# A change to a kernel

A Trainium2 kernel in Tile. Each change is traced through the code before it is run; then its result is given, and at the end why.

## The inputs

From the reference program:

~~~python
D_MODEL = 1024
BATCH = 1
SEQ = 512
DEPTH = 2
EPS = 1e-6
ROPE_THETA = 500000.0
Q_BLOCK = 128
D_FF = 2816
NEG_BIG = -1e30
FORCE_SCORE = 1e9
A_HEADS = 6
A_Q_RANK = 192
A_KV_RANK = 128
A_NOPE = 64
A_ROPE = 32
A_V = 64
B_HEADS = 6
B_KV_GROUPS = 2
B_HPG = B_HEADS // B_KV_GROUPS
B_DH = 64
B_ROT = B_DH // 4
CMP_LEN = 32
CMP_STRIDE = 16
SLC_LEN = 64
SLC_TOPN = 16
WINDOW = 512
C_HEADS = 4
C_DH = 32
C_ROT = C_DH // 4
MIX_WIDTH = A_HEADS * A_V + B_HEADS * B_DH + C_HEADS * 2 * C_DH
A_COLS = A_Q_RANK + A_KV_RANK + A_ROPE
B_COLS = B_HEADS * B_DH + 6 * B_KV_GROUPS * B_DH + 3 * B_HEADS
C_COLS = 3 * C_HEADS * 2 * C_DH
IN_COLS = A_COLS + B_COLS + C_COLS
kernel_name = 'hybrid_mla_nsa_diffattn_macaron'
~~~

The reference program's inputs, by name, type and shape:

~~~text
x: float32 [1, 512, 1024]
positions: int32 [1, 512]
ffn1_norm: float32 [2, 1024]
ffn1_wg: float32 [2, 1024, 2816]
ffn1_wu: float32 [2, 1024, 2816]
ffn1_wd: float32 [2, 2816, 1024]
mix_norm: float32 [2, 1024]
w_in: float32 [2, 1024, 2290]
mla_q_norm: float32 [2, 192]
mla_kv_norm: float32 [2, 128]
mla_w_uq: float32 [2, 192, 576]
mla_w_ukv: float32 [2, 128, 768]
nsa_pe_k: float32 [2, 32, 64]
nsa_pe_v: float32 [2, 32, 64]
nsa_phi_k1: float32 [2, 2048, 64]
nsa_phi_k2: float32 [2, 64, 64]
nsa_phi_v1: float32 [2, 2048, 64]
nsa_phi_v2: float32 [2, 64, 64]
diff_lq1: float32 [2, 32]
diff_lk1: float32 [2, 32]
diff_lq2: float32 [2, 32]
diff_lk2: float32 [2, 32]
diff_sub_norm: float32 [2, 64]
w_out: float32 [2, 1024, 1024]
ffn2_norm: float32 [2, 1024]
ffn2_wg: float32 [2, 1024, 2816]
ffn2_wu: float32 [2, 1024, 2816]
ffn2_wd: float32 [2, 2816, 1024]
final_norm: float32 [1024]
~~~

## The kernel

This version passes the check below.

~~~python
import math
from itertools import islice
from contextlib import ExitStack
import concourse.bass as bass
import concourse.tile as tile
from concourse import mybir
from concourse._compat import with_exitstack
F32 = mybir.dt.float32
F32R = mybir.dt.float32r
BF16 = mybir.dt.bfloat16
I32 = mybir.dt.int32
AF = mybir.ActivationFunctionType
ALU = mybir.AluOpType
AX = mybir.AxisListType
P = 128
T = 512
NT = T // P
D = 1024
KD = D // P
DFF = 2816
KF = DFF // P
L = 2
EPS = 1e-6
NB = 17
WPAD = 2 * (T + 32)
A_SCALE = 96.0 ** -0.5
B_SCALE = 64.0 ** -0.5
C_SCALE = 32.0 ** -0.5
INV_A = [float.fromhex(v) for v in (
    "0x1.0000000000000p+0", "0x1.c2ef780000000p-2", "0x1.8d27600000000p-3", "0x1.5dc95a0000000p-4",
    "0x1.3411900000000p-5", "0x1.0f53860000000p-6", "0x1.ddee9e0000000p-8", "0x1.a4ee400000000p-9",
    "0x1.72ba420000000p-10", "0x1.46831a0000000p-11", "0x1.1f91f00000000p-12", "0x1.fa8b860000000p-14",
    "0x1.be21880000000p-15", "0x1.88ec200000000p-16", "0x1.5a0f4e0000000p-17", "0x1.30c94e0000000p-18")]
INV_B = [float.fromhex(v) for v in (
    "0x1.0000000000000p+0", "0x1.8d27600000000p-3", "0x1.3411900000000p-5", "0x1.ddee9e0000000p-8",
    "0x1.72ba420000000p-10", "0x1.1f91f00000000p-12", "0x1.be21880000000p-15", "0x1.5a0f4e0000000p-17")]
INV_C = [float.fromhex(v) for v in (
    "0x1.0000000000000p+0", "0x1.3411900000000p-5", "0x1.72ba420000000p-10", "0x1.be21880000000p-15")]
T_POS = [(0, 0), (1, 0), (2, 0), (1, 384)]
C_ID, C_ONE, C_BLK, C_MSK, C_CM, C_C01, C_FRQ, C_SGN, C_END = 0, 128, 256, 384, 512, 640, 768, 771, 774
@with_exitstack
def tile_hybrid_trunk(ctx: ExitStack, tc: tile.TileContext, I, out, dbg=None):
    nc = tc.nc
    pe, ve, sc, gp, sy = nc.tensor, nc.vector, nc.scalar, nc.gpsimd, nc.sync
    cp = ctx.enter_context(tc.tile_pool(name="cp", bufs=1))
    wp = ctx.enter_context(tc.tile_pool(name="wp", bufs=1))
    bp = ctx.enter_context(tc.tile_pool(name="bp", bufs=1))
    tp = ctx.enter_context(tc.tile_pool(name="tp", bufs=1))
    sp = ctx.enter_context(tc.tile_pool(name="sp", bufs=1))
    pp = ctx.enter_context(tc.tile_pool(name="pp", bufs=1, space=bass.MemoryType.PSUM))
    dp = ctx.enter_context(tc.tile_pool(name="dp", bufs=1, space=bass.MemoryType.DRAM))
    uid = [0]
    def nm(s):
        uid[0] += 1
        return f"{s}_{uid[0]}"
    BANKS = {"m": 3, "s": 2, "t": 2, "o": 1}
    ALL = "mstmstmo"
    turn = [0]
    def psum(tags, shape=(P, T)):
        turn[0] += 1
        tag = tags[turn[0] % len(tags)]
        return pp.tile(list(shape), F32, tag=tag, name=nm("ps" + tag), bufs=BANKS[tag])
    def btile(dt=F32R, shape=(P, 2, T)):
        return bp.tile(list(shape), dt, tag="b", name=nm("b"), bufs=NB)
    PAIRS = {"qk": 8, "pt": 4}
    def pair(tag, dt=F32R):
        return bp.tile([P, 2, T], dt, tag=tag, name=nm(tag), bufs=PAIRS[tag])
    def tmp(dt=F32, shape=(P, T)):
        return tp.tile(list(shape), dt, tag="t", name=nm("t"), bufs=6)
    def wide():
        return tp.tile([P, 1280], F32, tag="pn", name=nm("pn"), bufs=4)
    def two():
        w = wide()
        return w[:, 0:T], w[:, T:2 * T]
    def loaded(src):
        t = tp.tile([P, T], F32, tag="xin", name=nm("xin"), bufs=2)
        sy.dma_start(t, src)
        return t
    def small(shape, tag, dt=F32, bufs=2):
        return sp.tile(list(shape), dt, tag=tag, name=nm(tag), bufs=bufs)
    def f32(ap):
        return ap.bitcast(F32) if ap.dtype == F32R else ap
    def split(src, hi, lo, scale=None, eng=ve):
        if scale is None:
            sc.copy(hi, src)
            return eng.tensor_tensor(lo, src, f32(hi), op=ALU.subtract)
        sc.mul(hi, src, scale)
        return eng.scalar_tensor_tensor(lo, src, scale, f32(hi), op0=ALU.mult, op1=ALU.subtract)
    def weights(src, rows=P, cols=8 * P, eng=gp):
        raw = wp.tile([P, 8 * P], F32, tag="raw", name=nm("raw"), bufs=2)
        sy.dma_start(raw[:rows, :cols], src)
        hl = wp.tile([P, 2, WPAD], F32R, tag="whl", name=nm("whl"), bufs=3)
        split(raw[:rows, :cols], hl[:rows, 0, :cols], hl[:rows, 1, :cols], eng=eng)
        return hl
    def move(dst, src):
        return sy.dma_start(f32(dst), f32(src))
    PASS = ((0, 0), (0, 1), (1, 0))
    def mm3(ps, pairs, first=True, last=True):
        n = len(pairs)
        for k, (w, x) in enumerate(pairs):
            for j, (a, b) in enumerate(PASS):
                pe.matmul(ps, w(a), x(b), start=first and k == 0 and j == 0, stop=last and k == n - 1 and j == 2)
    def rsqrt(ps, mul, r):
        ms, y = tmp(), tmp()
        ve.tensor_scalar(ms, ps, mul, EPS, op0=ALU.mult, op1=ALU.add)
        sc.activation(y, ms, AF.Ln)
        sc.activation(y, y, AF.Exp, scale=-0.5)
        ve.scalar_tensor_tensor(r, y, -0.5, y, op0=ALU.mult, op1=ALU.mult)
        ve.tensor_tensor(r, r, ms, op=ALU.mult)
        ve.scalar_tensor_tensor(r, r, 1.5, y, op0=ALU.add, op1=ALU.mult)
        return r
    cst = cp.tile([P, C_END], F32, name="cst")
    sy.dma_start(cst, I["consts"])
    ident = cst[:, C_ID:C_ID + P]
    ones = cst[:, C_ONE:C_ONE + P]
    blk = cst[:, C_BLK:C_BLK + P]
    cmask = cst[:, C_CM:C_CM + P].rearrange("p (i c) -> p i c", i=NT)
    c01 = cst[:, C_C01:C_C01 + P].rearrange("p (i c) -> p i c", i=NT)
    idb = cp.tile([P, P], BF16, name="idb")
    mskb = cp.tile([P, P], BF16, name="mskb")
    gp.tensor_copy(idb, ident)
    gp.tensor_copy(mskb, cst[:, C_MSK:C_MSK + P])
    gains = cp.tile([P, 3 * L + 1, KD], F32, name="gains")
    sy.dma_start(gains, I["gains"])
    xs = [I["xT"]]
    class Normed:
        def __init__(self, gi, final=False):
            self.gi, self.final, self.hl, self.acc = gi, final, [], None
            if xs[-1] is not I["xT"] or gi:
                xs.append(dp.tile([P, KD, T], F32, name=nm("xs")))
            self.keep = xs[-1]
        def take(self, m, x):
            if self.keep is not I["xT"] and not self.final:
                sy.dma_start(self.keep[:, m], x)
            g = gains[:, self.gi, m:m + 1]
            if self.final:
                if m % 2 == 0:
                    self.pair = btile(F32)
                gp.tensor_scalar(self.pair[:, m % 2], x, g, None, op0=ALU.mult)
                self.hl.append(self.pair[:, m % 2])
            else:
                t = btile()
                split(x, t[:, 0], t[:, 1], g)
                self.hl.append(t)
            sq = tmp()
            sc.activation(sq, x, AF.Square)
            if self.acc is not None:
                gp.tensor_tensor(sq, sq, self.acc, op=ALU.add)
            self.acc = sq
            if m == KD - 1:
                self.sum = psum("o")
                pe.matmul(self.sum, ones, self.acc, start=True, stop=True)
    tabs = dp.tile([3, 2, P, T], F32, name="tabs")
    def rotary():
        pos_i = tmp(I32)
        sy.dma_start(pos_i, I["positions"].broadcast_to([P, T]))
        pos = tmp()
        ve.tensor_copy(pos, pos_i)
        c1 = 6.28125
        c2 = float.fromhex("0x1.fb4p-10")
        c3 = 2 * math.pi - c1 - c2
        for g in range(3):
            n, r = two()
            ve.tensor_scalar(r, pos, cst[:, C_FRQ + g:C_FRQ + g + 1], None, op0=ALU.mult)
            ve.tensor_scalar(n, r, 1.0 / (2 * math.pi), 12582912.0, op0=ALU.mult, op1=ALU.add)
            ve.tensor_scalar(n, n, -12582912.0, None, op0=ALU.add)
            for c in (c1, c2, c3):
                ve.scalar_tensor_tensor(r, n, -c, r, op0=ALU.mult, op1=ALU.add)
            ve.tensor_scalar(r, r, 3.1415925, -3.1415925, op0=ALU.min, op1=ALU.max)
            s, h = two()
            sc.activation(s, r, AF.Sin)
            sc.activation(h, r, AF.Sin, scale=0.5)
            ve.tensor_scalar(s, s, cst[:, C_SGN + g:C_SGN + g + 1], None, op0=ALU.mult)
            ve.tensor_tensor(h, h, h, op=ALU.mult)
            ve.tensor_scalar(h, h, -2.0, 1.0, op0=ALU.mult, op1=ALU.add)
            sy.dma_start(tabs[g, 0], h)
            sy.dma_start(tabs[g, 1], s)
    last_silu = [None]
    def ffn(l, xn, wgu, wd, nxt, hook=None):
        rs = None
        hs = []
        for f in range(KF):
            if f == 4 and hook:
                hook()
            pss = []
            for j in range(2):
                w = weights(wgu[l, f, j], eng=ve)
                pj = psum(ALL)
                mm3(pj, [((lambda a, k=k: w[:, a, k * P:(k + 1) * P]), (lambda b, k=k: xn.hl[k][:, b])) for k in range(KD)])
                pss.append(pj)
            if rs is None:
                rs = rsqrt(xn.sum, 1.0 / D, small([P, T], "rstd"))
            g, u = two()
            ve.tensor_tensor(g, pss[0], rs, op=ALU.mult)
            last_silu[0] = sc.activation(g, g, AF.Silu)
            ve.tensor_tensor(u, pss[1], rs, op=ALU.mult)
            gp.tensor_tensor(u, u, g, op=ALU.mult)
            ht = pair("qk") if f < 8 else pair("pt") if f < 12 else btile()
            split(u, ht[:, 0], ht[:, 1])
            hs.append(ht)
        for m in range(KD):
            py = psum(ALL)
            for c0 in range(0, KF, 8):
                n = min(8, KF - c0)
                w = weights(wd[l, m, :, c0 * P:(c0 + n) * P], cols=n * P, eng=ve)
                mm3(py, [((lambda a, k=k: w[:, a, k * P:(k + 1) * P]),
                          (lambda b, k=k: hs[c0 + k][:, b])) for k in range(n)],
                    first=c0 == 0, last=c0 + n == KF)
            x = loaded(xn.keep[:, m])
            xo = tmp()
            ve.scalar_tensor_tensor(xo, py, 0.5, x, op0=ALU.mult, op1=ALU.add)
            nxt.take(m, xo)
    SWAP16 = [(i + 16) % 32 for i in range(32)]
    SWAP8 = [i + 8 if i < 8 else i - 8 if i < 16 else i for i in range(32)]
    SWAP4 = [i + 4 if i < 4 else i - 4 if i < 8 else i for i in range(32)]
    def rope(src, cos, sin, swap, r0=0, r1=P):
        t, sw = tmp()[r0:r1], tmp()[r0:r1]
        ve.stream_shuffle(sw, src, swap)
        ve.tensor_tensor(t, src, cos[r0:r1], op=ALU.mult)
        gp.tensor_tensor(sw, sw, sin[r0:r1], op=ALU.mult)
        gp.tensor_tensor(t, t, sw, op=ALU.add)
        return t
    def tables(g, by):
        t = btile(F32)
        for j in range(2):
            gp.tensor_tensor(t[:, j], loaded(tabs[g, j]), by, op=ALU.mult)
        return t[:, 0], t[:, 1]
    def mm(*args, **kw):
        return tc.keep_in_program_order(pe.matmul(*args, **kw))
    def mm3y(ps, pairs):
        n = len(pairs)
        for k, (w, x) in enumerate(pairs):
            for j, (a, b) in enumerate(PASS):
                mm(ps, w(a), x(b), start=k == j == 0, stop=k == n - 1 and j == 2)
                yield
    def turn_tile(dst, src, idn):
        return tc.keep_in_program_order(pe.transpose(dst, src, idn))
    def scores(passes, out):
        w = wide()
        pn = [w[:, 0:128], w[:, 128:384], w[:, 384:768], w[:, 768:1280]]
        sm = small([P, NT], "sm", bufs=4)
        for i in range(NT):
            n = (i + 1) * P
            ps = psum("s")
            for j, (q, k) in enumerate(passes):
                mm(ps[:, :n], q[:, i * P:n], k[:, :n], start=j == 0, stop=False)
            mm(ps[:, n - P:n], idb, mskb, start=False, stop=True)
            nmx = small([P, 1], "nmx", bufs=8)
            ve.reduce_max(nmx, ps[:, :n], axis=AX.X, negate=True)
            sc.activation(pn[i], ps[:, :n], AF.Exp, bias=nmx, accum_out=sm[:, i:i + 1])
            if i == NT - 1:
                out += [pn, sm]
            yield
    def turned(pn, pt):
        for b in range(3):
            bank = psum("t")
            for j in range(NT):
                bb, c = T_POS[j]
                if bb != b:
                    continue
                for i in range(j, NT):
                    o = c + (i - j) * P
                    turn_tile(bank[:, o:o + P], pn[i][:, j * P:(j + 1) * P], ident)
            n = 2 * P if b == 2 else T
            t = pair("pt") if b < 2 else tp.tile([P, 2, 2 * P], F32R, tag="pt2", name=nm("pt2"), bufs=2)
            split(bank[:, :n], t[:, 0, :n], t[:, 1, :n])
            pt.append(t)
            yield
    def weigh(po, pt, v, first, last):
        for j in range(NT):
            b, c = T_POS[j]
            ph, pl = (pt[b][:, k, c:c + T - j * P] for k in range(2))
            mm(po[:, j * P:], v[:, j], ph, start=first and j == 0, stop=False, skip_group_check=True)
            mm(po[:64, j * P:], v[:, j, 0:64], pl, start=False, stop=last and j == NT - 1, skip_group_check=True)
            if j == 0:
                yield
        yield
    def fold(po, dst):
        sc.copy(dst, po[64:128])
        ve.tensor_tensor(dst, po[0:64], dst, op=ALU.add)
    def scale_rows(pn, f):
        for i in range(NT):
            if i < 2:
                sc.mul(pn[i], pn[i], f[:, i:i + 1])
            else:
                ve.tensor_scalar(pn[i], pn[i], f[:, i:i + 1], None, op0=ALU.mult)
    def period(front, back, items, order):
        n = sum(k for k, _ in items)
        queue = [g for _, g in items]
        done, dots = 0, 0
        def work(upto):
            nonlocal done
            while queue and done < upto:
                if next(queue[0], queue) is queue:
                    queue.pop(0)
                else:
                    done += 1
        total = order.count(".")
        for c in order:
            if c == ".":
                dots += 1
                work(n * dots / total)
            elif c == "f" and front:
                next(front, None)
            elif c == "b" and back:
                next(back, None)
        for g in (front, back):
            for _ in g or ():
                pass
        while queue:
            for _ in queue.pop(0):
                pass
    def mix(l, xn, nxt):
        xg = xn.hl
        with tc.issue_after(last_silu[0].ins):
            table_set = sc.preload_act_table_set("natural_log_exp_and_others")
        rs = []
        S = {}
        ot = [None] * 8
        def norm():
            with tc.issue_after(table_set.ins):
                rs.append(rsqrt(xn.sum, 1.0 / D, small([P, T], "rstd")))
            ps = psum("t")
            for i in range(NT):
                pe.transpose(ps[:, i * 32:(i + 1) * 32], rs[0][:32, i * P:(i + 1) * P], ident[:32, :32])
            rn = small([P, NT], "rn")
            ve.tensor_copy(rn, ps[:, :P].rearrange("p (i c) -> p i c", i=NT)[:, :, 0])
            rs.append(rn)
        def project(c, done):
            w = weights(I["w_in"][l, c])
            pj = psum("m")
            yield from mm3y(pj, [((lambda a, k=k: w[:, a, k * P:(k + 1) * P]), (lambda b, k=k: xg[k][:, b])) for k in range(KD)])
            done(pj)
        def project0(c, tags, done):
            w = weights(I["w_in"][l, c])
            pj = psum(tags)
            mm3(pj, [((lambda a, k=k: w[:, a, k * P:(k + 1) * P]), (lambda b, k=k: xg[k][:, b])) for k in range(KD)])
            if not rs:
                norm()
            done(pj)
        def scaled(pj, by):
            t = tmp()
            ve.tensor_tensor(t, pj, by, op=ALU.mult)
            return t
        def halves(t, scale=None):
            hl = btile()
            n = t.shape[0]
            split(t, hl[:n, 0], hl[:n, 1], scale)
            return hl
        def park(t):
            d = dp.tile([P] + list(t.shape[1:]), F32, name=nm("park"))
            sy.dma_start(d, f32(t))
            return d
        def values(w2, key):
            w = [weights(w2[l, p]) for p in range(2)]
            v = S[key] = [btile(shape=(P, NT, 2, P)) for _ in range(2)]
            for i in range(NT):
                if i % 2 == 0:
                    pj = psum("m")
                o = 2 * P * (i % 2)
                yield from mm3y(pj[:, o:o + 2 * P], [((lambda a, k=k: xg[k][:, a, i * P:(i + 1) * P]),
                                                      (lambda b, k=k: w[k // 4][:, b, k % 4 * 2 * P:(k % 4 + 1) * 2 * P])) for k in range(KD)])
                if i % 2:
                    for j in (i - 1, i):
                        for c in range(2):
                            src = pj[:, (j % 2 * 2 + c) * P:(j % 2 * 2 + c + 1) * P].rearrange("p (h d) -> p h d", h=2)
                            split(src, v[c][:, j, :, 0:64], v[c][:, j, :, 64:128], rs[1][:, j:j + 1])
        def gathered(po, n, s):
            if s == 0:
                S["of"] = tmp()
            fold(po, S["of"][64 * s:64 * s + 64])
            if s == 1:
                ot[n] = halves(S["of"])
        def c_init():
            S["tab"] = tables(2, rs[0])
            dl = small([P, 4, 32], "dl", bufs=1)
            sy.dma_start(dl, I["diff_l"][l:l + 1].broadcast_to([P, 4, 32]))
            dn = S["dn"] = small([P, 1], "dn")
            sy.dma_start(dn, I["sub_norm"][l])
            lam0 = 0.8 - 0.6 * math.exp(-0.3 * l)
            ve.tensor_tensor(dl[:, 0:2], dl[:, 0:2], dl[:, 2:4], op=ALU.mult)
            le = small([P, 2], "le")
            ve.reduce_sum(le, dl[:, 0:2], axis=AX.X)
            sc.activation(le, le, AF.Exp)
            nlam = S["nlam"] = small([P, 1], "nlam")
            ve.tensor_tensor(nlam, le[:, 1:2], le[:, 0:1], op=ALU.subtract)
            ve.tensor_scalar(nlam, nlam, -lam0, None, op0=ALU.add)
            ve.tensor_scalar(dn, dn, 1.0 - lam0, None, op0=ALU.mult)
        def c_done(c):
            def done(pj):
                if "tab" not in S:
                    c_init()
                S[c] = park(halves(rope(pj, *S["tab"], SWAP4), C_SCALE if c < 14 else None))
            return done
        def c_proj(c):
            project0(c, "mos", c_done(c))
        def c_load(h):
            a, s = h // 2, h % 2
            qk = S["cqk", h] = [pair("qk"), pair("qk")]
            for c in range(2):
                src = S[12 + 2 * c + a][64 * s:64 * s + 64].rearrange("(m r) j n -> j r m n", m=2)
                for j in range(3):
                    move(qk[c][32 * j:32 * j + 32], src[PASS[j][1 - c]])
        def c_front(h):
            qk = S["cqk", h]
            pns = []
            for m in range(2):
                o = []
                yield from scores([(qk[0][:96, m], qk[1][:96, m])], o)
                ve.reciprocal(o[1], o[1])
                pns.append(o)
            (p1, s1), (p2, s2) = pns
            ve.tensor_scalar(s2, s2, S["nlam"], None, op0=ALU.mult)
            for j in range(NT):
                sc.mul(p2[j], p2[j], s2[:, j:j + 1])
                ve.scalar_tensor_tensor(p1[j], p1[j], s1[:, j:j + 1], p2[j], op0=ALU.mult, op1=ALU.add)
            S["c", h] = p1
        def c_back(h):
            a, s = h // 2, h % 2
            pt = []
            yield from turned(S["c", h], pt)
            po = psum("o")
            yield from weigh(po, pt, S["cv"][a][:, :, s], True, True)
            if s == 0:
                S["of"] = tmp()
            fold(po, S["of"][64 * s:64 * s + 64])
            if s == 1:
                q = S["csq"] = tmp()
                S["cof"] = S["of"]
                sc.activation(q, S["of"], AF.Square)
        def c_norm(a):
            pj = psum("t")
            mm(pj, blk, S["csq"], start=True, stop=True)
            of = S["cof"]
            ve.tensor_tensor(of, of, rsqrt(pj, 1.0 / 64, tmp()), op=ALU.mult)
            ot[a] = park(halves(of, S["dn"]))
            yield
        def a_query0(pj):
            mg = S["mg"] = small([P, 3], "mg")
            sy.dma_start(mg, I["mla_g"][l])
            t = scaled(pj, rs[0])
            q = S["aq0"] = tmp()
            sc.activation(q, t, AF.Square)
            S["ca0"] = halves(t, mg[:, 0:1])
        def a_query1(pj):
            mg = S["mg"]
            t = S["at1"] = scaled(pj, rs[0])
            q = S["aq1"] = tmp()
            sc.activation(q[:64], t[:64], AF.Square)
            ca1 = S["ca1"] = halves(t[:64], mg[:64, 1:2])
            kp = rope(t[64:96], loaded(tabs[0, 0]), loaded(tabs[0, 1]), SWAP16, 64, 96)
            split(kp, ca1[64:96, 0], ca1[64:96, 1])
        def a_norm():
            pq = psum("t")
            mm(pq, ones, S["aq0"], start=True, stop=False)
            mm(pq, ones[:64], S["aq1"][:64], start=False, stop=True)
            rq = rsqrt(pq, 1.0 / 192, tmp())
            ta = S["ta"] = btile(F32)
            ve.tensor_scalar(ta[0:64, 0], rq[0:64], A_SCALE, None, op0=ALU.mult)
            for j in range(2):
                ve.scalar_tensor_tensor(ta[64:96, j], loaded(tabs[0, j])[64:96], A_SCALE, rq[64:96], op0=ALU.mult, op1=ALU.mult)
            yield
            gps = psum("t")
            for i in range(NT):
                turn_tile(gps[:, i * 32:(i + 1) * 32], S["at1"][96:128, i * P:(i + 1) * P], ident[96:128, 96:128])
            gate = S["gate"] = small([P, NT, 32], "gate", bufs=1)
            gf = gate.rearrange("p i c -> p (i c)")
            sc.activation(gf, gps[:, :P], AF.Exp, scale=-1.0)
            ve.tensor_scalar(gf, gf, 1.0, None, op0=ALU.add)
            ve.reciprocal(gf, gf)
            yield
        def a_latent0(pj):
            t = S["at2"] = scaled(pj, rs[0])
            q = S["aq2"] = tmp()
            sc.activation(q, t, AF.Square)
        def a_latent1():
            t = S["at2"]
            pk = psum("t")
            mm(pk, ones, S["aq2"], start=True, stop=True)
            rk = rsqrt(pk, 1.0 / P, tmp())
            ve.scalar_tensor_tensor(t, t, S["mg"][:, 2:3], rk, op0=ALU.mult, op1=ALU.mult)
            S["ca2"] = halves(t)
            yield
        def a_values(a):
            ca2 = S["ca2"]
            w = S["wa", a] = weights(I["w_a"][l, a], cols=640)
            pj = psum("m")
            for i in range(NT):
                yield from mm3y(pj[:, i * P:(i + 1) * P], [((lambda b: ca2[:, b, i * P:(i + 1) * P]), (lambda c: w[:, c, 384:512]))])
            v = S["av", a] = bp.tile([P, NT, 2, P], F32R, tag="qk", name=nm("qk"), bufs=PAIRS["qk"])
            p4 = pj.rearrange("p (i h d) -> p i h d", i=NT, h=2)
            split(p4, v[:, :, :, 0:64], v[:, :, :, 64:128])
        def a_keys(a):
            ca1, ca2, w = S["ca1"], S["ca2"], S["wa", a]
            pk = psum("m")
            yield from mm3y(pk, [((lambda c: w[:, c, 512:640]), (lambda b: ca2[:, b]))])
            for j in range(2):
                k = S["ak", 2 * a + j] = pair("qk")
                split(pk[64 * j:64 * j + 64], k[0:64, 0], k[0:64, 1])
                move(k[64:96], ca1[64:96])
        def a_query(h):
            a, s = h // 2, h % 2
            w, ca0, ca1, ta = S["wa", a], S["ca0"], S["ca1"], S["ta"]
            q = S["aq", h] = pair("qk")
            pj = psum("m")
            yield from mm3y(pj[:96], [((lambda c: w[:, c, 96 * s:96 * s + 96]), (lambda b: ca0[:, b])),
                                      ((lambda c: w[:64, c, 192 + 96 * s:192 + 96 * s + 96]), (lambda b: ca1[:64, b]))])
            t, sw = tmp(), tmp()
            ve.tensor_tensor(t[:96], pj[:96], ta[:96, 0], op=ALU.mult)
            ve.stream_shuffle(sw[64:96], pj[64:96], SWAP16)
            gp.tensor_tensor(sw[64:96], sw[64:96], ta[64:96, 1], op=ALU.mult)
            gp.tensor_tensor(t[64:96], t[64:96], sw[64:96], op=ALU.add)
            split(t[:96], q[:96, 0], q[:96, 1])
        def a_front(h):
            q, k = S["aq", h], S["ak", h]
            o = []
            yield from scores([(q[:96, b], k[:96, c]) for c, b in PASS], o)
            pn, sm = S["a", h] = o
            ve.reciprocal(sm, sm)
            scale_rows(pn, sm)
        def a_back(h):
            a, s = h // 2, h % 2
            pt = []
            yield from turned(S["a", h][0], pt)
            po = psum("o")
            yield from weigh(po, pt, S["av", a][:, :, s], True, True)
            gathered(po, 2 + a, s)
            if s == 1 and a < 2:
                ot[2 + a] = park(ot[2 + a])
        def b_rope(c):
            def done(pj):
                if "tabb" not in S:
                    S["tabb"] = tables(1, rs[0])
                S["b", c] = park(halves(rope(pj, *S["tabb"], SWAP8), B_SCALE if c < 6 else None))
            return project(c, done)
        def b_token():
            def done(pj):
                S["b", 9] = park(halves(scaled(pj, rs[0])))
            return project(9, done)
        def compress(n):
            d, phi, pe_t = (S["b", 8], I["phi_k1"], I["pe_k"]) if n == "k" else (S["b", 9], I["phi_v1"], I["pe_v"])
            pt = small([64, 32], "pe", bufs=1)
            sy.dma_start(pt, pe_t[l])
            ph = small([64, 2, 32], "peh", F32R, bufs=1)
            split(pt, ph[:, 0], ph[:, 1])
            xt = wp.tile([P, 2, WPAD], F32R, tag="whl", name=nm("whl"), bufs=3)
            k = xt.rearrange("p j (g n) -> p j g n", g=2)
            src = d.rearrange("(g d) j n -> d j g n", g=2)
            pb = ph.unsqueeze(2).broadcast_to([64, 2, 2, 32])
            for j in range(2):
                move(k[0:64, j, :, 0:T], src[:, j])
                move(k[64:128, j, :, 0:T - 8], src[:, j, :, 8:])
                move(k[0:64, j, :, T:], pb[:, j])
                move(k[64:128, j, :, T:T + 24], pb[:, j, :, 8:])
            xk = xt.rearrange("p j (g n b) -> p j g n b", g=2, b=16)
            w = weights(phi[l])
            pj = psum("m")
            p3 = pj[:, :68].rearrange("p (g n) -> p g n", g=2)
            yield from mm3y(p3, [((lambda a, b=b: w[:, a, b * P:(b + 1) * P]), (lambda a, b=b: xk[:, a, :, :, b])) for b in range(8)])
            y1 = small([64, 2, 34], "y1", bufs=1)
            sc.copy(y1, p3[64:128])
            bias = small([64, 1], "cb")
            ve.tensor_tensor(bias, p3[0:64, 0, 32:33], y1[:, 0, 33:34], op=ALU.add)
            z = small([64, 2, 32], "cz", bufs=1)
            gp.memset(z, 0.0)
            ve.scalar_tensor_tensor(z[:, :, 0:31], p3[0:64, :, 0:31], bias, y1[:, :, 1:32], op0=ALU.add, op1=ALU.add)
            e = small([64, 2, 32], "ce", bufs=1)
            sc.activation(e, z, AF.Exp, scale=-1.0)
            ve.tensor_scalar(e, e, 1.0, None, op0=ALU.add)
            ve.reciprocal(e, e)
            ve.tensor_tensor(z, z, e, op=ALU.mult)
            zh = S["z", n] = small([64, 2, 64], "czh", F32R)
            split(z.rearrange("p g c -> p (g c)"), zh[:, 0], zh[:, 1])
        def b_queries(i):
            q = pair("qk")
            src = S["b", 3 + i].rearrange("(s d) j n -> j d s n", s=2)
            for j in range(2):
                move(q[64 * j:64 * j + 64], src[j])
            S["q", 2 * i], S["q", 2 * i + 1] = q[:, 0], q[:, 1]
        def compressed0():
            zk, zv = S["z", "k"], S["z", "v"]
            p2h = weights(I["phi2"][l], 64, 192)
            pj = psum("m")
            yield from mm3y(pj[:, :64], [((lambda a: p2h[:64, a, 0:128]), (lambda b: zk[:, b]))])
            kc = S["kc"] = small([P, 2, 2, 32], "kc", F32R, bufs=1)
            split(pj[:, :64].rearrange("p (g c) -> p g c", g=2), kc[:, :, 0], kc[:, :, 1])
            pj = psum("m")
            for g in range(2):
                yield from mm3y(pj[:32, 64 * g:64 * g + 64], [((lambda a: zv[:, a, 32 * g:32 * g + 32]), (lambda b: p2h[:64, b, 128:192]))])
            vc = small([32, 2, P], "vc", F32R, bufs=1)
            split(pj[:32, :P].rearrange("p (g d) -> p g d", g=2), vc[:, :, 0:64], vc[:, :, 64:128])
            vca = S["vca"] = small([P, 6, P], "vca", F32R, bufs=1)
            gp.memset(f32(vca), 0.0)
            for h in range(6):
                r = 32 * (h % 4)
                move(vca[r:r + 32, h], vc[:, h // 3])
        def compressed1():
            kc = S["kc"]
            S["ct"] = []
            for i0 in (0, 2):
                t = tmp()
                S["ct"].append(t)
                t4 = t[:, :384].rearrange("p (i h c) -> p i h c", i=2, h=6)
                for i in range(2):
                    p4 = psum("m")[:, :384].rearrange("p (h b c) -> p h b c", h=6, b=2)
                    for h in range(6):
                        mm(p4[:, h], S["q", h][:, (i0 + i) * P:(i0 + i + 1) * P], kc[:, h // 3], start=True, stop=True)
                        yield
                    ve.tensor_tensor(t4[:, i], p4[:, :, 0], cmask[:, i0 + i].unsqueeze(1).broadcast_to([P, 6, 32]), op=ALU.add)
                    ve.tensor_tensor(t4[:, i], p4[:, :, 1], t4[:, i], op=ALU.add)
                mx = small([P, 2, 6], "cmx")
                ve.reduce_max(mx, t4, axis=AX.X)
                ve.tensor_tensor(t4, t4, mx.unsqueeze(3).broadcast_to([P, 2, 6, 32]), op=ALU.subtract)
                sc.activation(t[:, :384], t[:, :384], AF.Exp)
                ve.reduce_sum(mx, t4, axis=AX.X)
                ve.reciprocal(mx, mx)
                gc = S["gate"][:, i0:i0 + 2, 0:18].rearrange("p i (h b) -> p i h b", b=3)[:, :, :, 0]
                ve.tensor_tensor(mx, mx, gc, op=ALU.mult)
                gp.tensor_tensor(t4, t4, c01[:, i0:i0 + 2].unsqueeze(2).broadcast_to([P, 2, 6, 32]), op=ALU.mult)
                gp.tensor_tensor(t4, t4, mx.unsqueeze(3).broadcast_to([P, 2, 6, 32]), op=ALU.mult)
        def compressed2():
            pca = S["pca"] = [btile(), btile()]
            cb = [psum("t"), psum("t")]
            for i in range(NT):
                t, o, r = S["ct"][i // 2], i * P, i % 2 * 192
                turn_tile(cb[0][:, o:o + P], t[:, r:r + P], ident)
                turn_tile(cb[1][:64, o:o + P], t[:, r + P:r + 192], ident)
            split(cb[0], pca[0][:, 0], pca[0][:, 1])
            split(cb[1][:64], pca[1][:64, 0], pca[1][:64, 1])
            yield
        def b_keys(c, g):
            k = S["k", c, g] = btile()
            for d in range(2):
                S["last"] = move(k[64 * d:64 * d + 64], S["b", 6 + c][64 * g:64 * g + 64])
        def b_front(h, c):
            k = S["k", c, h // 3]
            o = []
            yield from scores([(S["q", h], k[:, j]) for j in range(2)], o)
            pn, sm = S["b", h, c] = o
            ve.reciprocal(sm, sm)
            ve.tensor_tensor(sm, sm, S["gate"][:, :, 3 * h + 1 + c], op=ALU.mult)
            scale_rows(pn, sm)
        def b_back(h, c):
            g, s = h // 3, h % 2
            pt = []
            yield from turned(S["b", h, c][0], pt)
            if c == 0:
                S["po"] = psum("o")
            po = S["po"]
            yield from weigh(po, pt, S["bv"][c][:, :, g], c == 0, False)
            if c == 1:
                n = P if h < 4 else 64
                pa, va = S["pca"][h // 4], S["vca"]
                mm(po, va[:n, h], pa[:n, 0], start=False, stop=False, skip_group_check=True)
                mm(po[:64], va[:n, h, 0:64], pa[:n, 1], start=False, stop=True, skip_group_check=True)
                gathered(po, 5 + h // 2, s)
        def out_init():
            S["x"] = []
            with tc.issue_after(S["last"].ins):
                for i in range(4):
                    t = btile()
                    move(t, ot[i])
                    ot[i] = t
                for m in range(0, KD, 2):
                    t = btile(F32)
                    sy.dma_start(t, xn.keep[:, m:m + 2])
                    S["x"] += [t[:, 0], t[:, 1]]
        def out_part(m, c0, tags="m"):
            x = S["x"]
            w = weights(I["w_out"][l, m, :, c0 * P:(c0 + 4) * P], cols=4 * P, eng=ve if c0 else gp)
            py = psum(tags)
            yield from mm3y(py, [((lambda a, k=k: w[:, a, k * P:(k + 1) * P]), (lambda b, k=k: ot[c0 + k][:, b])) for k in range(4)])
            ve.tensor_tensor(x[m], py, x[m], op=ALU.add)
            if c0:
                nxt.take(m, x[m])
        def do(f, *args):
            f(*args)
            return
            yield
        CP, AP, BP = "f.f..f.f.bf.bf.bf.bf.b...", "ff.b.f.b.f.b.b.b..", "ff.b.f.b.f.b.b.b."
        P1 = lambda c, done: (24, project(c, done))
        BR = lambda c: (24, b_rope(c))
        c_proj(12), c_proj(14)
        project0(0, "mos", a_query0), project0(1, "mos", a_query1)
        c_proj(13)
        c_load(0), c_load(1)
        AV, AK, AQ = (lambda a: (12, a_values(a))), (lambda a: (3, a_keys(a))), (lambda h: (6, a_query(h)))
        period(c_front(0), None, [P1(15, c_done(15)), (2, a_norm()), (96, values(I["w_vc"], "cv"))], CP)
        c_load(2)
        period(c_front(1), c_back(0), [P1(2, a_latent0), BR(8)], CP)
        c_load(3)
        period(c_front(2), c_back(1), [(1, a_latent1()), (24, b_token())], CP)
        period(c_front(3), c_back(2), [AV(0), AK(0), (1, c_norm(0)), AQ(0), BR(3), AQ(1)], CP)
        period(a_front(0), c_back(3), [BR(4), BR(5)], AP)
        period(a_front(1), a_back(0), [AV(1), AK(1), AQ(2), (1, c_norm(1)), (24, compress("k")), AQ(3)], AP)
        period(a_front(2), a_back(1), [BR(6), BR(7)], AP)
        V = values(I["w_vb"], "bv")
        period(a_front(3), a_back(2), [AV(2), AK(2), AQ(4), (24, compress("v")), AQ(5)], AP)
        for i in range(3):
            b_queries(i)
        b_keys(0, 0), b_keys(1, 0)
        period(a_front(4), a_back(3), [(48, islice(V, 48)), (9, compressed0())], AP)
        period(a_front(5), a_back(4), [(16, islice(V, 16)), (24, compressed1()), (32, V)], AP)
        out_init()
        n = [(h, c) for h in range(6) for c in range(2)]
        part = (st for m in range(KD) for st in out_part(m, 0))
        O = lambda k: (k, islice(part, k))
        period(b_front(0, 0), a_back(5), [O(8), (1, compressed2())], BP)
        for j in range(12):
            if j == 4:
                b_keys(0, 1), b_keys(1, 1)
            period(b_front(*n[j + 1]) if j < 11 else None, b_back(*n[j]), [O(8)], BP)
        for _ in part:
            pass
        for m in range(KD):
            for _ in out_part(m, 4, ALL):
                pass
    nx = Normed(0)
    for m in range(KD):
        nx.take(m, loaded(I["xT"][:, m]))
    for l in range(L):
        xn, nx = nx, Normed(3 * l + 1)
        ffn(l, xn, I["ffn1_gu"], I["ffn1_d"], nx, rotary if l == 0 else None)
        if dbg == "ffn1":
            break
        xn, nx = nx, Normed(3 * l + 2)
        mix(l, xn, nx)
        if dbg == "mix":
            break
        xn, nx = nx, Normed(3 * l + 3, l == L - 1)
        ffn(l, xn, I["ffn2_gu"], I["ffn2_d"], nx)
    if dbg:
        for m in range(KD):
            sy.dma_start(out[:, m], loaded(nx.keep[:, m]))
        return
    rs = rsqrt(nx.sum, 1.0 / D, small([P, T], "rstd"))
    for m in range(KD):
        o = tmp()
        (gp if m % 3 == 2 else ve).tensor_tensor(o, nx.hl[m], rs, op=ALU.mult)
        sy.dma_start(out[:, m], o)
def _consts():
    import numpy as np
    c = np.zeros((P, C_END), np.float32)
    i = np.arange(P)
    c[:, C_ID:C_ID + P] = np.eye(P)
    c[:, C_ONE:C_ONE + P] = 1.0
    c[:, C_BLK:C_BLK + P] = (i[:, None] // 64 == i[None, :] // 64)
    c[:, C_MSK:C_MSK + P] = np.where(i[None, :] > i[:, None], -1e30, 0.0)
    for t in range(NT):
        q = t * P + i[:, None]
        j = np.arange(32)[None, :]
        ok = (16 * j + 31 <= q) & (j < 31)
        c[:, C_CM + 32 * t:C_CM + 32 * t + 32] = np.where(ok, 0.0, -1e30)
        c[:, C_C01 + 32 * t:C_C01 + 32 * t + 32] = ok
    for g, (inv, per) in enumerate(((INV_A, 32), (INV_B, 64), (INV_C, 32))):
        n = len(inv)
        for p in range(P):
            r = p % per
            if r < 2 * n:
                c[p, C_FRQ + g] = inv[r % n]
                c[p, C_SGN + g] = -1.0 if r < n else 1.0
    return c
def _lay(inputs):
    import numpy as np
    v = {k: np.asarray(a) for k, a in inputs.items()}
    o = {"consts": _consts()}
    o["xT"] = v["x"][0].T.reshape(KD, P, T).transpose(1, 0, 2)
    o["positions"] = v["positions"]
    g = [v[n][l] for l in range(L) for n in ("ffn1_norm", "mix_norm", "ffn2_norm")] + [v["final_norm"]]
    o["gains"] = np.stack(g).reshape(3 * L + 1, KD, P).transpose(2, 0, 1)
    for f in ("ffn1", "ffn2"):
        w = np.stack([v[f + "_wg"], v[f + "_wu"]], 1)
        o[f + "_gu"] = w.reshape(L, 2, KD, P, KF, P).transpose(0, 4, 1, 3, 2, 5).reshape(L, KF, 2, P, KD * P)
        o[f + "_d"] = v[f + "_wd"].reshape(L, KF, P, KD, P).transpose(0, 3, 2, 1, 4).reshape(L, KD, P, KF * P)
    B, C = 352, 352 + 1170
    cols = list(range(0, 128)) + list(range(128, 192)) + list(range(320, 352))
    gates = list(range(B + 1152, B + 1170))
    wi = v["w_in"]
    pad = np.zeros((L, D, 14), np.float32)
    bq = list(range(B, B + 384))
    kv = B + 384
    part = {n: list(range(kv + 128 * j, kv + 128 * j + 128)) for j, n in enumerate(("kc", "vc", "ks", "vs", "kw", "vw"))}
    rest = list(range(192, 320)) + bq + part["ks"] + part["kw"] + part["kc"] + part["vc"] + part["vs"] + part["vw"] + list(range(C, C + 768))
    w = np.concatenate([wi[:, :, cols], wi[:, :, gates], pad, wi[:, :, rest]], 2)
    wk = w.reshape(L, 2, KD // 2, P, 18, P)
    o["w_in"] = w.reshape(L, KD, P, 18, P).transpose(0, 3, 2, 1, 4).reshape(L, 18, P, KD * P)[:, :16]
    for n, c in (("w_vb", 10), ("w_vc", 16)):
        o[n] = wk[:, :, :, :, c:c + 2].transpose(0, 1, 3, 2, 4, 5).reshape(L, 2, P, KD * P)
    zero = np.zeros((L, 64), np.float32)
    o["mla_g"] = np.stack([v["mla_q_norm"][:, :P], np.concatenate([v["mla_q_norm"][:, P:], zero], 1), v["mla_kv_norm"]], 2)
    uq = np.concatenate([v["mla_w_uq"], np.zeros((L, 64, 576), np.float32)], 1).reshape(L, 2, P, 3, 192)
    kvw = v["mla_w_ukv"].reshape(L, P, 3, 2, 2, 64)
    o["w_a"] = np.concatenate([uq[:, 0], uq[:, 1], kvw[:, :, :, :, 1].reshape(L, P, 3, P), kvw[:, :, :, :, 0].reshape(L, P, 3, P)],
                              3).transpose(0, 2, 1, 3)
    for n in "kv":
        ph = v[f"nsa_phi_{n}1"].reshape(L, 2, 2, 8, 64, 64)
        o[f"phi_{n}1"] = ph.transpose(0, 2, 4, 3, 1, 5).reshape(L, P, 8 * P)
        o[f"pe_{n}"] = v[f"nsa_pe_{n}"].transpose(0, 2, 1)
    o["phi2"] = np.concatenate([v["nsa_phi_k2"], v["nsa_phi_k2"], v["nsa_phi_v2"]], 2)
    o["diff_l"] = np.stack([v["diff_lq1"], v["diff_lq2"], v["diff_lk1"], v["diff_lk2"]], 1)
    o["sub_norm"] = np.concatenate([v["diff_sub_norm"], v["diff_sub_norm"]], 1)[:, :, None]
    rows = list(range(768, 1024)) + list(range(768))
    wo = v["w_out"][:, rows]
    o["w_out"] = wo.reshape(L, KD, P, KD, P).transpose(0, 3, 2, 1, 4).reshape(L, KD, P, KD * P)
    return {k: np.ascontiguousarray(a) for k, a in o.items()}
def kernel(**inputs):
    import numpy as _np
    import concourse.bacc as _bacc
    import concourse.tile as _tile
    from concourse import mybir as _mybir
    from concourse.bass_utils import run_bass_kernel_spmd as _run
    nc = _bacc.Bacc("TRN2", target_bir_lowering=False, num_devices=1)
    arrays, args = {}, {}
    for name, a in _lay(inputs).items():
        arrays[f"in_{name}_dram"] = a
        args[name] = nc.dram_tensor(f"in_{name}_dram", a.shape, _mybir.dt.from_np(a.dtype), kind="ExternalInput").ap()
    out = nc.dram_tensor("out_0_dram", (P, KD, T), F32, kind="ExternalOutput").ap()
    with _tile.TileContext(nc, schedule_with_timeline_sim=True) as tc:
        tile_hybrid_trunk(tc, args, out)
    r = _run(nc, [arrays], core_ids=[0])
    got = r.results[0]["out_0_dram"]
    return _np.ascontiguousarray(got.transpose(1, 0, 2).reshape(D, T).T[None])
~~~

## The check

Each version is built for the chip and then run in the instruction-level simulator with its race detector on. The run must end, and the outputs must be finite and agree with the reference within bounds. A version can fail by a data race, a semaphore race, a deadlock, NaN or inf, wrong values, a read of memory that it has not written, or a refusal by the build. The simulator fills memory that was never written with NaN and refuses most reads of bytes that still belong to an earlier tile. Tile gives a tile its slot at its first write; tiles of one tag take their slots in the order in which the code first writes them, while other ready work may be reordered; a deadlock over slots is found when the kernel is built.

## Change 1, to the kernel above

~~~diff
--- before.py
+++ after.py
@@ -102,8 +102,8 @@
                 pe.matmul(ps, w(a), x(b), start=first and k == 0 and j == 0, stop=last and k == n - 1 and j == 2)
     def rsqrt(ps, mul, r):
         ms, y = tmp(), tmp()
+        sc.activation(y, ps, AF.Ln, bias=epst, scale=mul)
         ve.tensor_scalar(ms, ps, mul, EPS, op0=ALU.mult, op1=ALU.add)
-        sc.activation(y, ms, AF.Ln)
         sc.activation(y, y, AF.Exp, scale=-0.5)
         ve.scalar_tensor_tensor(r, y, -0.5, y, op0=ALU.mult, op1=ALU.mult)
         ve.tensor_tensor(r, r, ms, op=ALU.mult)
@@ -120,6 +120,8 @@
     mskb = cp.tile([P, P], BF16, name="mskb")
     gp.tensor_copy(idb, ident)
     gp.tensor_copy(mskb, cst[:, C_MSK:C_MSK + P])
+    epst = cp.tile([P, 1], F32, name="epst")
+    gp.memset(epst, EPS)
     gains = cp.tile([P, 3 * L + 1, KD], F32, name="gains")
     sy.dma_start(gains, I["gains"])
     xs = [I["xT"]]
@@ -147,9 +149,9 @@
             if self.acc is not None:
                 gp.tensor_tensor(sq, sq, self.acc, op=ALU.add)
             self.acc = sq
-            if m == KD - 1:
-                self.sum = psum("o")
-                pe.matmul(self.sum, ones, self.acc, start=True, stop=True)
+        def total(self, product, tags="o"):
+            self.sum = psum(tags)
+            product(self.sum, ones, self.acc, start=True, stop=True)
     tabs = dp.tile([3, 2, P, T], F32, name="tabs")
     def rotary():
         pos_i = tmp(I32)
@@ -189,6 +191,7 @@
                 mm3(pj, [((lambda a, k=k: w[:, a, k * P:(k + 1) * P]), (lambda b, k=k: xn.hl[k][:, b])) for k in range(KD)])
                 pss.append(pj)
             if rs is None:
+                xn.total(pe.matmul, ALL)
                 rs = rsqrt(xn.sum, 1.0 / D, small([P, T], "rstd"))
             g, u = two()
             ve.tensor_tensor(g, pss[0], rs, op=ALU.mult)
@@ -213,12 +216,12 @@
     SWAP16 = [(i + 16) % 32 for i in range(32)]
     SWAP8 = [i + 8 if i < 8 else i - 8 if i < 16 else i for i in range(32)]
     SWAP4 = [i + 4 if i < 4 else i - 4 if i < 8 else i for i in range(32)]
-    def rope(src, cos, sin, swap, r0=0, r1=P):
+    def rope(src, cos, sin, swap, r0=0, r1=P, eng=gp):
         t, sw = tmp()[r0:r1], tmp()[r0:r1]
         ve.stream_shuffle(sw, src, swap)
         ve.tensor_tensor(t, src, cos[r0:r1], op=ALU.mult)
-        gp.tensor_tensor(sw, sw, sin[r0:r1], op=ALU.mult)
-        gp.tensor_tensor(t, t, sw, op=ALU.add)
+        eng.tensor_tensor(sw, sw, sin[r0:r1], op=ALU.mult)
+        eng.tensor_tensor(t, t, sw, op=ALU.add)
         return t
     def tables(g, by):
         t = btile(F32)
@@ -318,26 +321,36 @@
         S = {}
         ot = [None] * 8
         def norm():
+            xn.total(mm)
             with tc.issue_after(table_set.ins):
                 rs.append(rsqrt(xn.sum, 1.0 / D, small([P, T], "rstd")))
+        def norm_token():
             ps = psum("t")
             for i in range(NT):
-                pe.transpose(ps[:, i * 32:(i + 1) * 32], rs[0][:32, i * P:(i + 1) * P], ident[:32, :32])
+                turn_tile(ps[:, i * 32:(i + 1) * 32], rs[0][:32, i * P:(i + 1) * P], ident[:32, :32])
             rn = small([P, NT], "rn")
             ve.tensor_copy(rn, ps[:, :P].rearrange("p (i c) -> p i c", i=NT)[:, :, 0])
             rs.append(rn)
-        def project(c, done):
-            w = weights(I["w_in"][l, c])
+        def project(c, done, eng=gp):
+            w = weights(I["w_in"][l, c], eng=eng)
             pj = psum("m")
             yield from mm3y(pj, [((lambda a, k=k: w[:, a, k * P:(k + 1) * P]), (lambda b, k=k: xg[k][:, b])) for k in range(KD)])
             done(pj)
-        def project0(c, tags, done):
-            w = weights(I["w_in"][l, c])
-            pj = psum(tags)
-            mm3(pj, [((lambda a, k=k: w[:, a, k * P:(k + 1) * P]), (lambda b, k=k: xg[k][:, b])) for k in range(KD)])
-            if not rs:
-                norm()
-            done(pj)
+        def project2(c0, c1):
+            cs = []
+            for c in (c0, c1):
+                w = weights(I["w_in"][l, c], eng=ve)
+                cs.append((c, w, psum("m")))
+            for part in (range(KD - 1), range(KD - 1, KD)):
+                for c, w, pj in cs:
+                    for k in part:
+                        for j, (a, b) in enumerate(PASS):
+                            f = pe.matmul if c == c0 and k == j == 0 else mm
+                            f(pj, w[:, a, k * P:(k + 1) * P], xg[k][:, b], start=k == j == 0, stop=k == KD - 1 and j == 2)
+                    if c == c0 and part[0] == 0:
+                        norm()
+            for c, w, pj in cs:
+                c_done(c, ve)(pj)
         def scaled(pj, by):
             t = tmp()
             ve.tensor_tensor(t, pj, by, op=ALU.mult)
@@ -351,8 +364,8 @@
             d = dp.tile([P] + list(t.shape[1:]), F32, name=nm("park"))
             sy.dma_start(d, f32(t))
             return d
-        def values(w2, key):
-            w = [weights(w2[l, p]) for p in range(2)]
+        def values(w2, key, eng=gp):
+            w = [weights(w2[l, p], eng=eng) for p in range(2)]
             v = S[key] = [btile(shape=(P, NT, 2, P)) for _ in range(2)]
             for i in range(NT):
                 if i % 2 == 0:
@@ -386,14 +399,12 @@
             ve.tensor_tensor(nlam, le[:, 1:2], le[:, 0:1], op=ALU.subtract)
             ve.tensor_scalar(nlam, nlam, -lam0, None, op0=ALU.add)
             ve.tensor_scalar(dn, dn, 1.0 - lam0, None, op0=ALU.mult)
-        def c_done(c):
+        def c_done(c, eng=gp):
             def done(pj):
                 if "tab" not in S:
                     c_init()
-                S[c] = park(halves(rope(pj, *S["tab"], SWAP4), C_SCALE if c < 14 else None))
+                S[c] = park(halves(rope(pj, *S["tab"], SWAP4, eng=eng), C_SCALE if c < 14 else None))
             return done
-        def c_proj(c):
-            project0(c, "mos", c_done(c))
         def c_load(h):
             a, s = h // 2, h % 2
             qk = S["cqk", h] = [pair("qk"), pair("qk")]
@@ -436,8 +447,7 @@
             ot[a] = park(halves(of, S["dn"]))
             yield
         def a_query0(pj):
-            mg = S["mg"] = small([P, 3], "mg")
-            sy.dma_start(mg, I["mla_g"][l])
+            mg = S["mg"]
             t = scaled(pj, rs[0])
             q = S["aq0"] = tmp()
             sc.activation(q, t, AF.Square)
@@ -470,6 +480,8 @@
             ve.reciprocal(gf, gf)
             yield
         def a_latent0(pj):
+            mg = S["mg"] = small([P, 3], "mg")
+            sy.dma_start(mg, I["mla_g"][l])
             t = S["at2"] = scaled(pj, rs[0])
             q = S["aq2"] = tmp()
             sc.activation(q, t, AF.Square)
@@ -680,17 +692,25 @@
         CP, AP, BP = "f.f..f.f.bf.bf.bf.bf.b...", "ff.b.f.b.f.b.b.b..", "ff.b.f.b.f.b.b.b."
         P1 = lambda c, done: (24, project(c, done))
         BR = lambda c: (24, b_rope(c))
-        c_proj(12), c_proj(14)
-        project0(0, "mos", a_query0), project0(1, "mos", a_query1)
-        c_proj(13)
+        CP, AP, BP = "f.f..f.f.bf.bf.bf.bf.b...", "ff.b.f.b.f.b.b.b..", "ff.b.f.b.f.b.b.b."
+        P1 = lambda c, done: (24, project(c, done))
+        BR = lambda c: (24, b_rope(c))
+        AV, AK, AQ = (lambda a: (12, a_values(a))), (lambda a: (3, a_keys(a))), (lambda h: (6, a_query(h)))
+        project2(12, 14)
         c_load(0), c_load(1)
-        AV, AK, AQ = (lambda a: (12, a_values(a))), (lambda a: (3, a_keys(a))), (lambda h: (6, a_query(h)))
-        period(c_front(0), None, [P1(15, c_done(15)), (2, a_norm()), (96, values(I["w_vc"], "cv"))], CP)
+        V = values(I["w_vc"], "cv", ve)
+        for c in (13, 15):
+            for _ in project(c, c_done(c, ve), ve):
+                pass
+        norm_token()
+        for _ in V:
+            pass
+        period(c_front(0), None, [P1(2, a_latent0), P1(0, a_query0)], CP)
         c_load(2)
-        period(c_front(1), c_back(0), [P1(2, a_latent0), BR(8)], CP)
+        period(c_front(1), c_back(0), [(1, a_latent1()), P1(1, a_query1), BR(8)], CP)
         c_load(3)
-        period(c_front(2), c_back(1), [(1, a_latent1()), (24, b_token())], CP)
-        period(c_front(3), c_back(2), [AV(0), AK(0), (1, c_norm(0)), AQ(0), BR(3), AQ(1)], CP)
+        period(c_front(2), c_back(1), [(2, a_norm()), (24, b_token()), AV(0), AK(0)], CP)
+        period(c_front(3), c_back(2), [AQ(0), (1, c_norm(0)), BR(3), AQ(1)], CP)
         period(a_front(0), c_back(3), [BR(4), BR(5)], AP)
         period(a_front(1), a_back(0), [AV(1), AK(1), AQ(2), (1, c_norm(1)), (24, compress("k")), AQ(3)], AP)
         period(a_front(2), a_back(1), [BR(6), BR(7)], AP)
@@ -698,8 +718,9 @@
         period(a_front(3), a_back(2), [AV(2), AK(2), AQ(4), (24, compress("v")), AQ(5)], AP)
         for i in range(3):
             b_queries(i)
-        b_keys(0, 0), b_keys(1, 0)
+        b_keys(0, 0)
         period(a_front(4), a_back(3), [(48, islice(V, 48)), (9, compressed0())], AP)
+        b_keys(1, 0)
         period(a_front(5), a_back(4), [(16, islice(V, 16)), (24, compressed1()), (32, V)], AP)
         out_init()
         n = [(h, c) for h in range(6) for c in range(2)]
@@ -733,6 +754,7 @@
         for m in range(KD):
             sy.dma_start(out[:, m], loaded(nx.keep[:, m]))
         return
+    nx.total(pe.matmul)
     rs = rsqrt(nx.sum, 1.0 / D, small([P, T], "rstd"))
     for m in range(KD):
         o = tmp()
~~~

### Trace

1. The hunks, in order.
 - `rsqrt`: Ln now reads `ps` directly with `bias=epst, scale=mul`, and `ms` is written second.
 - `epst`: a new [128,1] fp32 tile in pool `cp`, memset by GpSimd.
 - `take`/`total`: the sum matmul leaves `take`; `acc` (tag "t") lives until `total`.
 - `ffn`: calls `total` with `ALL` banks.
 - `rope`: gains `eng`.
 - `norm`/`norm_token` are split; `project` gains `eng`; `project2` replaces `project0` (two "m" banks, one "o").
 - `values`, `c_done`: gain `eng`; `c_proj` goes.
 - `mg`: its load moves from `a_query0` to `a_latent0`.
 - Schedule: the periods are rearranged; `b_keys(1, 0)` moves one period later.
 - Tail: `nx.total(pe.matmul)`.

2. `rsqrt`. Is the new operand legal and written? `epst` is written by `gp.memset(epst, EPS)` while the constants are set up, before any call. The nested function looks the name up when called. The Trainium skill's ScalarE page gives ACTIVATE as func(scale*in+bias), bias a [128,1] pointer operand, and PSUM is readable by ScalarE. All callers pass full 128-partition `ps`, so the shapes agree. ScalarE and VectorE now both read one bank. The skill's PSUM page makes simultaneous reads of one bank a collision, but Tile serializes any same-bank pair of two engines within a tensor. `y` still feeds Exp, then the unchanged Newton step with `ms`, so the value stays the same up to rounding.

3. Space. Bytes per partition:
 - cp: 3104+256+256+224+32 = 3872.
 - raw 8192, whl 26112, b 69632, qk 32768, pt 16384, pt2 4096.
 - t 12288, pn 20480, xin 4096.
 - sp tags, padded to 32: 12832.

 The sum is 210752, against about 208 KiB. It fits with about 2,000 spare.

4. `total`. Can `acc` lose its slot or be missed? Between the last `take` and `total`, ffn issues weights and two PSUM groups and takes no `tmp`; mix issues `project2` work, likewise none; the tail calls it at once. Every `xn.sum` reader (ffn, `norm`, tail) has a `total` before it. In ffn, three consecutive entries of "mstmstmo", wrapping, never need more than a tag's bufs: "m,o,m" needs two of three "m", and every other triple is also within BANKS. `pss[0]` and `pss[1]` wait on `rs`, which waits on the third bank; that bank is free, so no cycle forms.

5. `project2(12, 14)`. First trip: part is 0..6; c=12 runs 21 matmuls, start only at k=j=0. Then `norm()` puts `total` into "o"; c=14 runs 21. Second part is k=7 for both, with stop at j=2. `part[0] == 0` holds only for the first range, so `norm` runs once. Each group has its own bank, so one start clears nothing of the other. The first matmul of c=12 is outside the kept order, but its accumulators follow it through the write dependence. `total` waits on `acc`, which depends on ffn's evacuation and not on later PE work. Two whl slots of three and two "m" banks of three are used. Closed.

6. `c_done(c, ve)`: the products in `rope` now run on VectorE with both SBUF inputs from partition 0, so there is no quadrant mismatch. `c_init` reads `rs[0]`, appended by `norm`.

7. `norm_token` and `rs[1]`. `V = values(...)` is a generator, so its body starts only at `for _ in V`. By then `norm_token()` has appended `rn`, after projections 13 and 15. `split(..., rs[1][:, j:j + 1])` finds it. The two whl tiles of V follow released ones.

8. Names across the new periods.
 - Period c_front(0): queue items are drained in order, so `a_latent0` sets `S["mg"]` and loads it before `a_query0` reads `mg[:, 0:1]`.
 - Period c_front(1): `a_latent1` reads `at2`, `aq2`, `mg`; then `a_query1` reads `mg`.
 - Period c_front(2): `a_norm` reads `aq0`, `aq1`, `at1` and writes `ta`, `gate`; `AV(0)` reads `ca2`, `AK(0)` reads `ca1`.
 - Period c_front(3): `AQ(0)` reads `wa`, `ca0`, `ca1`, `ta`.

 Each producer precedes its consumer. `c_load(2)` needs S[13] and S[15], both parked before.

9. Do the six "t" slots deadlock, with longer-lived tiles?
 - Period one ends with at2, aq2, aq0: three.
 - `a_latent1` adds y, ms, rk: exactly six, and aq2 goes after the `pk` matmul.
 - `a_query1`: aq0, at1, aq1 plus rope's t and sw makes five; `of` from c_back(0) makes six. BR(8): aq0, at1, aq1, of, t, sw: six.
 - `a_norm`: aq0, aq1, at1, of plus y, ms fill six, and rq would be a seventh. Does rq wait on something that waits on rq? aq0 and aq1 are last read by the two `pq` matmuls, which precede y and need no rq. They release, and rq takes one.
 - End of period three: cof and csq remain. Period four: AQ(0) makes four; `c_norm` makes five with y, ms, r; c_back(2)'s `of` makes six at most.

 No wait cycle.

10. "b", 17 slots. xg 8, cv 2, ca0, ca2, ca1, tabb, ta make 15, with a transient halves at 16; the C table ends with projection 15. Later k(0,0), the two bv tiles and k(1,0) come as xg drains, with ca tiles gone; delaying k(1,0) only lowers the earlier count. `S["last"]` is still set before `out_init`.

11. "qk", eight slots: the four `c_load` calls take eight. AV(0) is the ninth and AK(0) the tenth and eleventh. They reuse tiles of heads 0 and 1, whose readers c_front(0) and c_front(1) are complete in program order by then. AQ(0) takes head 1's last; AQ(1) waits for c_front(2), already issued. whl: wa0 with b_token, or with BR(3), is two of three.

12. PSUM "t": `pk` precedes c_back(0)'s banks; `pq` and `gps` come in the first dot of period three, before its turned banks. Each is evacuated by work that needs no later PE instruction.

13. Weighing. The riskiest new access is rq in `a_norm` with all six temporaries taken; it is closed by the matmuls `mm(pq, ones, S["aq0"], ...)` and `mm(pq, ones[:64], S["aq1"][:64], ...)`, which release two slots first. Nothing found leads to a wrong value, an unwritten read or a refusal. The forecast is that the version passes.

Verdict before the run: it passes the check (chance of passing: 85 in 100).

### Result

The version passed the check.

## Why change 1 passed

A near version deadlocked:

~~~text
DeadlockException: Deadlock detected!
Tile peh_1977_12126 (needed by I-12127, InstTensorCopy from kernel.py::85) is waiting for a slot of tag 'peh' of pool 'sp' (bufs=1); all of that tag's slots are held by peh_1900_11770.
Tile cz_1989_12195 (needed by I-12196, InstMemset from kernel.py::577) is waiting for a slot of tag 'cz' of pool 'sp' (bufs=1); all of that tag's slots are held by cz_1912_11839.
Tile xin_1268_7687 (needed by I-7688, InstDMACopy from kernel.py::77) is waiting for a slot of tag 'xin' of pool 'tp' (bufs=2); all of that tag's slots are held by xin_1246_7502, xin_1257_7594.
[cut]
~~~

From that version to this one:

~~~diff
--- before.py
+++ after.py
@@ -150,6 +150,6 @@
                 gp.tensor_tensor(sq, sq, self.acc, op=ALU.add)
             self.acc = sq
-        def total(self, product):
-            self.sum = psum("o")
+        def total(self, product, tags="o"):
+            self.sum = psum(tags)
             product(self.sum, ones, self.acc, start=True, stop=True)
     tabs = dp.tile([3, 2, P, T], F32, name="tabs")
@@ -192,5 +192,5 @@
                 pss.append(pj)
             if rs is None:
-                xn.total(pe.matmul)
+                xn.total(pe.matmul, ALL)
                 rs = rsqrt(xn.sum, 1.0 / D, small([P, T], "rstd"))
             g, u = two()
~~~

The easiest place to break is the sum's bank in `ffn`. Now `xn.total(pe.matmul, ALL)` runs after both gate/up groups have taken banks. Neither group can be evacuated before `rs`, and `rs` needs the sum. So the sum must not ask for a bank that a group holds.

"o" has one buffer. Counting `psum` calls gives 53 in an `ffn` and 249 in `mix`, hence 302 before layer 0's second `ffn`. Its `pss[0]` is call 303, and 303 % 8 = 7, which is "o" in "mstmstmo"; `pss[1]` is "m". In the near version, `psum("o")` then waits for `pss[0]`, which waits on `rs`, which waits on the sum: a cycle. By the same count no other `ffn` has "o" in its pair. Here the sum is call 305, tag "s". Any three consecutive tags fit `BANKS`.

The message's printed lines ('peh', 'cz', 'xin') are waiters, likely downstream; the pair over "o" is likely in the cut part. The two differing hunks are the whole difference. The rule comes from the code and the stated slot allocation at first write.

The earlier passing kernel made the sum in `take`, before the groups, so it never waited on them. `norm` and the tail may keep "o": `project2` holds only "m" banks, and the tail holds none.

On a chip. No chip run of this version is shown, and a pass in the simulator leaves that open.

The trace in hindsight. Step 4 decided it: three consecutive entries always fit, so "no cycle forms". It argued for every position and did not find that layer 0's second `ffn` puts `pss[0]` in "o".

Step 10 is false in "come as xg drains": `values(I["w_vb"], "bv")` reads all eight `xg` tiles for each `i`, and its last steps run in the period of `a_front(5)`, after `b_keys(1, 0)`. So these tiles come with all eight held; 8 + 2 + 2 = 12 of 17, so its conclusion stands.

The byte total 210752 and the six-slot "t" count recompute. The pass settles the slot doubts of steps 9 to 12 for this build.

To carry over. When a matmul moves behind groups that wait on its result, check that those groups cannot hold every buffer of its PSUM tag, counting the rotating tag at every call site, since only one `ffn` of four may hit it.
